# Main body moved behind the Tile context: raw buffers and semaphores, first loads issued inside Tile, semaphores cleared by hand at the end

A Trainium2 kernel in Tile, reviewed for correctness before it was run.

## The reference

~~~python
import numpy as np
def setup_inputs():
    batch, n_heads, seq_t, seq_s, channels = 8, 12, 512, 512, 64
    return {
        "x": np.random.randn(batch, n_heads, seq_t, channels).astype(np.float32),
        "y": np.random.randn(batch, n_heads, seq_s, channels).astype(np.float32),
    }
def reference(x: np.ndarray, y: np.ndarray) -> np.ndarray:
    return np.einsum('bhtc,bhsc->bhts', x, y).astype(np.float32)
import numpy as _np_drawn
_drawn = setup_inputs
def setup_inputs():
    _np_drawn.random.seed(105514959)
    return _drawn()
~~~

## The kernel before

This version passed the check below.

~~~python
from contextlib import ExitStack
import concourse.bass as bass
import concourse.tile as tile
from concourse import bass_utils, mybir
from concourse._compat import with_exitstack
@with_exitstack
def kernel_body(
    ctx: ExitStack,
    tc: tile.TileContext,
    x: bass.AP,
    y: bass.AP,
    out: bass.AP,
):
    nc = tc.nc
    B, H, T, C = x.shape
    _, _, S, _ = y.shape
    P = 128
    G = 16
    Q = P // G
    R = T // Q
    NG = B * H // G
    NH = 2 * NG
    V = G // 4
    K = 8
    E = R // K
    D = 32
    SLOTS = 5
    fp32 = mybir.dt.float32
    bf16 = mybir.dt.bfloat16
    u32 = mybir.dt.uint32
    COPY = mybir.ActivationFunctionType.Copy
    assert C == 2 * D and S == T and R == 2 * D and Q * V == D
    xv = x.rearrange("b h t c -> (b h t c)").rearrange("(g p n) -> g p n", p=P, n=R * C)
    yv = y.rearrange("b h t c -> (b h t c)").rearrange("(g p n) -> g p n", p=P, n=R * C)
    ov = out.rearrange("b h t s -> (b h t s)").rearrange(
        "(o u h q n) -> o h q u n", u=2, h=V, q=Q * E, n=K * S
    )
    sb = ctx.enter_context(tc.tile_pool(name="sb", bufs=1))
    ps = ctx.enter_context(tc.tile_pool(name="ps", bufs=1, space=bass.MemoryType.PSUM))
    slots = [sb.tile([P, K * S], fp32, name=f"slot{i}") for i in range(SLOTS)]
    xks = [sb.tile([P, R, C], bf16, name=f"xk{i}") for i in range(NG - 1)]
    ybs = [[sb.tile([P, R // 2 * D], u32, name=f"yb{h}{i}") for i in range(NG - 1 + h)] for h in range(2)]
    xbs = [sb.tile([P, K * E * D], u32, name=f"xb{half}") for half in range(2)]
    xTs = [sb.tile([P, K * D * E], u32, name=f"xT{i}") for i in range(2)]
    yTs = [sb.tile([P, D * R // 2], u32, name=f"yT{i}") for i in range(2)]
    pms = [ps.tile([P, 4, S], fp32, name=f"pm{i}") for i in range(2)]
    engines = {"act": nc.scalar, "dve": nc.vector, "pool": nc.gpsimd, "pe": nc.tensor, "sp": nc.sync}
    sems, ticks, known, snaps, writer, readers = {}, {}, {e: {} for e in engines}, {}, {}, {}
    def need(name, points):
        best = {}
        for p, v in points:
            if known[name].get(p, 0) < v:
                best[p] = max(best.get(p, 0), v)
        for p, v in list(best.items()):
            if any(snaps[q, w].get(p, 0) >= v for q, w in best.items() if q != p):
                del best[p]
        for p, v in best.items():
            engines[name].wait_ge(sems[p], v)
            known[name][p] = v
            for q, w in snaps[p, v].items():
                known[name][q] = max(known[name].get(q, 0), w)
    def emit(name, make, reads=(), writes=(), dma=None):
        points = [writer[r] for r in (*reads, *writes) if r in writer]
        points += [v for w in writes for v in readers.get(w, ())]
        if name == "pool" and name in ticks:
            points.append((name, ticks[name]))
        need(name, points)
        p, step = (name, 1) if dma is None else (f"dma{dma}", 16)
        if p not in sems:
            sems[p] = tc.alloc_semaphore(p)
        make().then_inc(sems[p], step)
        at = (p, ticks.get(p, 0) + step)
        ticks[p] = at[1]
        snaps[at] = {**known[name], p: at[1]}
        if dma is None:
            snaps[at][name] = at[1]
        for r in reads:
            readers.setdefault(r, []).append(at)
        for w in writes:
            writer[w], readers[w] = at, []
    made_slots, loaded, later, late = [], {}, [], (V * NH - V - 1, V * NH - 1)
    in_front = ["dve", "pool", "dve", "act"]
    def copy(name, dst, src, reads, writes):
        emit(
            name,
            lambda: nc.scalar.activation(dst, src, COPY)
            if name == "act"
            else engines[name].tensor_copy(dst, src),
            reads,
            writes,
        )
    def both(i):
        return [("slot", i, 0), ("slot", i, 1)]
    def slot():
        made_slots.append(len(made_slots) % SLOTS)
        return made_slots[-1]
    def load(n):
        i = loaded[n] = slot()
        emit(
            "sp",
            lambda: nc.sync.dma_start(slots[i], (yv if n % 2 else xv)[n // 2]),
            writes=both(i),
            dma=i,
        )
    def compress(n):
        i = loaded.pop(n)
        g = n // 2
        if n % 2 == 0:
            xk = g % (NG - 1)
            dst = xks[xk].rearrange("p r c -> p (r c)")
            copy("act", dst, slots[i], both(i), [("xk", xk)])
            return
        ys = slots[i].rearrange("p (r c) -> p r c", c=C)
        for half in range(2):
            b = g % (NG - 1 + half)
            yv2 = ybs[half][b].bitcast(bf16).rearrange("p (j c w) -> p j w c", j=R // 2, w=2)
            for ch in range(2):
                copy(
                    in_front[2 * half + ch],
                    yv2[ch * 64:(ch + 1) * 64],
                    ys[half * 64:(half + 1) * 64, :, ch * D:(ch + 1) * D].rearrange(
                        "p (j w) c -> p j w c", w=2
                    ),
                    both(i),
                    [("yb", half, b, ch)],
                )
    def mix(i, name, part):
        g, half = divmod(i, 2)
        ch, u = divmod(part, 2)
        lo = half * 64 + u * D
        xk = g % (NG - 1)
        xv2 = xbs[half].bitcast(bf16).rearrange("p (k e c u) -> p k e c u", k=K, e=E, u=2)
        copy(
            name,
            xv2[part * D:(part + 1) * D, :, :, :, u],
            xks[xk][lo:lo + D, :, ch * D:(ch + 1) * D].rearrange("p (e k) c -> p k e c", k=K),
            [("xk", xk)],
            [("xb", half, part)],
        )
    def transposes(i):
        g, half = divmod(i, 2)
        b = g % (NG - 1 + half)
        emit(
            "dve",
            lambda: nc.vector.transpose(
                xTs[half].rearrange("p (k r e) -> p k e r", k=K, e=E),
                xbs[half].rearrange("p (k e c) -> p k e c", k=K, e=E),
            ),
            [("xb", half, part) for part in range(4)],
            [("xT", half)],
        )
        emit(
            "dve",
            lambda: nc.vector.transpose(
                yTs[half].rearrange("p (r j) -> p j r", r=D),
                ybs[half][b].rearrange("p (j c) -> p j c", c=D),
            ),
            [("yb", half, b, ch) for ch in range(2)],
            [("yT", half)],
        )
    def products(o, k):
        i, h = divmod(o, V)
        xT = xTs[i % 2].bitcast(bf16).rearrange("p (k h m) -> p k h m", k=K, h=V)
        yT = yTs[i % 2].bitcast(bf16)
        for j in range(4):
            last = nc.tensor.matmul(
                pms[k // 4][:, j, :], xT[:, k + j, h, :], yT[:, h * S:(h + 1) * S],
                start=True, stop=True,
            )
        return last
    def by_act(o):
        return o % 3 == 2 or o >= V * NH - V
    def store(o, s):
        i, h = divmod(o, V)
        name = "act" if by_act(o) else "sp"
        emit(
            name,
            lambda: engines[name].dma_start(ov[i, h], slots[s]),
            reads=both(s),
            dma=s,
        )
    def result(o, s):
        ot = slots[s].rearrange("p (r s) -> p r s", s=S)
        for k in range(0, K, 4):
            pm = k // 4
            half = o // V % 2
            emit("pe", lambda: products(o, k), [("xT", half), ("yT", half)], [("pm", pm)])
            copy("dve" if o in late else "act", ot[:, k:k + 4, :], pms[pm], [("pm", pm)], [("slot", s, pm)])
            if k == 0:
                while later:
                    store(*later.pop())
        if by_act(o):
            later.append((o, s))
        else:
            store(o, s)
    def prepare(i):
        if i < NH:
            transposes(i)
        if i + 1 < NH:
            for part in range(4):
                mix(i + 1, "dve", part)
    with tc.tile_critical():
        load(0)
        for half, name in enumerate(("dve", "pool")):
            emit(
                name,
                lambda: engines[name].memset(xbs[half], 0.0),
                writes=[("xb", half, part) for part in range(4)],
            )
        need("sp", [("pool", 1)])
        for g in range(1, SLOTS):
            load(g)
        front = []
        for n in range(2 * NG):
            if n == 11:
                result(3, slot())
            compress(n)
            mix(n // 4, "pool", n % 4)
            if n == 4:
                transposes(0)
            if n < 5:
                load(n + SLOTS)
            elif n in (6, 8):
                load(n // 2 + 7)
            elif n < 10:
                front.append(slot())
            if n > 7 and n < 11:
                result(n - 8, front[n - 8])
            if n == 9:
                transposes(1)
        prepare(2)
        for o in range(V, V * NH):
            result(o, slot())
            if o % V == V - 1:
                prepare(o // V + 2)
        store(*later.pop())
        for i, name in enumerate(("dve", "pool", "dve", "pe", "act")):
            need(name, [(f"dma{i}", ticks[f"dma{i}"])])
_INS = ['x', 'y']
_OUTS = [((8, 12, 512, 512), 'float32')]
def kernel(**inputs):
    import numpy as _np
    import concourse.bacc as _bacc
    import concourse.tile as _tile
    from concourse import mybir as _mybir
    from concourse.bass_utils import run_bass_kernel_spmd as _run
    nc = _bacc.Bacc("TRN2", target_bir_lowering=False, num_devices=1)
    arrays, args = {}, []
    for name in _INS:
        a = _np.ascontiguousarray(inputs[name])
        if a.dtype.kind in "iu":
            a = a.astype(_np.int64)
        arrays[f"in_{name}_dram"] = a
        args.append(nc.dram_tensor(f"in_{name}_dram", a.shape, _mybir.dt.from_np(a.dtype), kind="ExternalInput").ap())
    for i, (shape, dtype) in enumerate(_OUTS):
        dt = _mybir.dt.from_np(_np.dtype(dtype))
        args.append(nc.dram_tensor(f"out_{i}_dram", shape, dt, kind="ExternalOutput").ap())
    with _tile.TileContext(nc) as tc:
        kernel_body(tc, *args)
    r = _run(nc, [arrays], core_ids=[0])
    got = tuple(r.results[0][f"out_{i}_dram"] for i in range(len(_OUTS)))
    return got[0]
~~~

## The change

The change lets Tile schedule only the first five input loads, then closes and compiles the context so that its closing barrier overlaps with those DMAs in flight. The rest of the kernel follows as raw instructions ordered by the kernel's own `need` and `emit` bookkeeping. Buffers, PSUM tensors and semaphores come from `nc`, so they outlive the context. GPSIMD finally waits for all work and clears every semaphore, leaving the last store's until last.

~~~diff
--- before.py
+++ after.py
@@ -34,17 +34,17 @@
     yv = y.rearrange("b h t c -> (b h t c)").rearrange("(g p n) -> g p n", p=P, n=R * C)
     ov = out.rearrange("b h t s -> (b h t s)").rearrange(
         "(o u h q n) -> o h q u n", u=2, h=V, q=Q * E, n=K * S
     )
-    sb = ctx.enter_context(tc.tile_pool(name="sb", bufs=1))
-    ps = ctx.enter_context(tc.tile_pool(name="ps", bufs=1, space=bass.MemoryType.PSUM))
-    slots = [sb.tile([P, K * S], fp32, name=f"slot{i}") for i in range(SLOTS)]
-    xks = [sb.tile([P, R, C], bf16, name=f"xk{i}") for i in range(NG - 1)]
-    ybs = [[sb.tile([P, R // 2 * D], u32, name=f"yb{h}{i}") for i in range(NG - 1 + h)] for h in range(2)]
-    xbs = [sb.tile([P, K * E * D], u32, name=f"xb{half}") for half in range(2)]
-    xTs = [sb.tile([P, K * D * E], u32, name=f"xT{i}") for i in range(2)]
-    yTs = [sb.tile([P, D * R // 2], u32, name=f"yT{i}") for i in range(2)]
-    pms = [ps.tile([P, 4, S], fp32, name=f"pm{i}") for i in range(2)]
+    def buffer(name, width, dtype):
+        return nc.alloc_sbuf_tensor(name, [P, width], dtype)[:, :]
+    slots = [buffer(f"slot{i}", K * S, fp32) for i in range(SLOTS)]
+    xks = [buffer(f"xk{i}", R * C, bf16) for i in range(NG - 1)]
+    ybs = [[buffer(f"yb{h}{i}", R // 2 * D, u32) for i in range(NG - 1 + h)] for h in range(2)]
+    xbs = [buffer(f"xb{half}", K * E * D, u32) for half in range(2)]
+    xTs = [buffer(f"xT{i}", K * D * E, u32) for i in range(2)]
+    yTs = [buffer(f"yT{i}", D * R // 2, u32) for i in range(2)]
+    pms = [nc.alloc_psum_tensor(f"pm{i}", [P, 4, S], fp32)[:, :, :] for i in range(2)]
     engines = {"act": nc.scalar, "dve": nc.vector, "pool": nc.gpsimd, "pe": nc.tensor, "sp": nc.sync}
     sems, ticks, known, snaps, writer, readers = {}, {}, {e: {} for e in engines}, {}, {}, {}
     def need(name, points):
         best = {}
@@ -66,9 +66,9 @@
             points.append((name, ticks[name]))
         need(name, points)
         p, step = (name, 1) if dma is None else (f"dma{dma}", 16)
         if p not in sems:
-            sems[p] = tc.alloc_semaphore(p)
+            sems[p] = nc.alloc_semaphore(p)
         make().then_inc(sems[p], step)
         at = (p, ticks.get(p, 0) + step)
         ticks[p] = at[1]
         snaps[at] = {**known[name], p: at[1]}
@@ -106,10 +106,9 @@
         i = loaded.pop(n)
         g = n // 2
         if n % 2 == 0:
             xk = g % (NG - 1)
-            dst = xks[xk].rearrange("p r c -> p (r c)")
-            copy("act", dst, slots[i], both(i), [("xk", xk)])
+            copy("act", xks[xk], slots[i], both(i), [("xk", xk)])
             return
         ys = slots[i].rearrange("p (r c) -> p r c", c=C)
         for half in range(2):
             b = g % (NG - 1 + half)
@@ -132,9 +131,9 @@
         xv2 = xbs[half].bitcast(bf16).rearrange("p (k e c u) -> p k e c u", k=K, e=E, u=2)
         copy(
             name,
             xv2[part * D:(part + 1) * D, :, :, :, u],
-            xks[xk][lo:lo + D, :, ch * D:(ch + 1) * D].rearrange("p (e k) c -> p k e c", k=K),
+            xks[xk].rearrange("p (e k c) -> p k e c", e=E, k=K)[lo:lo + D, :, :, ch * D:(ch + 1) * D],
             [("xk", xk)],
             [("xb", half, part)],
         )
     def transposes(i):
@@ -199,44 +198,50 @@
         if i + 1 < NH:
             for part in range(4):
                 mix(i + 1, "dve", part)
     with tc.tile_critical():
-        load(0)
-        for half, name in enumerate(("dve", "pool")):
-            emit(
-                name,
-                lambda: engines[name].memset(xbs[half], 0.0),
-                writes=[("xb", half, part) for part in range(4)],
-            )
-        need("sp", [("pool", 1)])
-        for g in range(1, SLOTS):
-            load(g)
-        front = []
-        for n in range(2 * NG):
-            if n == 11:
-                result(3, slot())
-            compress(n)
-            mix(n // 4, "pool", n % 4)
-            if n == 4:
-                transposes(0)
-            if n < 5:
-                load(n + SLOTS)
-            elif n in (6, 8):
-                load(n // 2 + 7)
-            elif n < 10:
-                front.append(slot())
-            if n > 7 and n < 11:
-                result(n - 8, front[n - 8])
-            if n == 9:
-                transposes(1)
-        prepare(2)
-        for o in range(V, V * NH):
-            result(o, slot())
-            if o % V == V - 1:
-                prepare(o // V + 2)
-        store(*later.pop())
-        for i, name in enumerate(("dve", "pool", "dve", "pe", "act")):
-            need(name, [(f"dma{i}", ticks[f"dma{i}"])])
+        for n in range(SLOTS):
+            load(n)
+    tc.close()
+    tc.compile()
+    for half, name in enumerate(("dve", "pool")):
+        emit(
+            name,
+            lambda: engines[name].memset(xbs[half], 0.0),
+            writes=[("xb", half, part) for part in range(4)],
+        )
+    front = []
+    for n in range(2 * NG):
+        if n == 11:
+            result(3, slot())
+        compress(n)
+        mix(n // 4, "pool", n % 4)
+        if n == 4:
+            transposes(0)
+        if n < 5:
+            load(n + SLOTS)
+        elif n in (6, 8):
+            load(n // 2 + 7)
+        elif n < 10:
+            front.append(slot())
+        if n > 7 and n < 11:
+            result(n - 8, front[n - 8])
+        if n == 9:
+            transposes(1)
+    prepare(2)
+    for o in range(V, V * NH):
+        result(o, slot())
+        if o % V == V - 1:
+            prepare(o // V + 2)
+    store(*later.pop())
+    emit("act", nc.scalar.nop)
+    last = f"dma{made_slots[-1]}"
+    others = [p for p in sems if p != last]
+    need("pool", [(p, ticks[p]) for p in others])
+    for p in others:
+        nc.gpsimd.sem_clear(sems[p])
+    need("pool", [(last, ticks[last])])
+    nc.gpsimd.sem_clear(sems[last])
 _INS = ['x', 'y']
 _OUTS = [((8, 12, 512, 512), 'float32')]
 def kernel(**inputs):
     import numpy as _np
~~~

## The check

The check is the build for the chip, then a run in the instruction-level simulator with its race detector on. The run must end, and the outputs must be finite and agree with the reference within bounds. The ways it can end:

A. it passes
B. a data race: two accesses to the same memory (SBUF, PSUM or DRAM) that nothing orders, a PSUM bank conflict among them
C. a semaphore race: a wait that different increments can meet, or an increment or clear that is not ordered with a wait and can change what the wait sees
D. deadlock or hang: instructions wait on each other for ever, whether the build finds the cycle, the simulator stops, or the run times out
E. NaN or inf turns up in an output or on the way
F. wrong values: finite, but they differ from the reference by more than the check allows
G. a read of memory that was never written or still holds another tile's data, or an access out of bounds
H. the build refuses the kernel: no space, an operand or instruction that the hardware rules do not allow, or a check of the builder such as low-precision accumulation
I. the chip stops the program with an error

## The review, before the run

**Teardown clears (highest risk).** GPSIMD clears every semaphore, so each clear must follow every increment of that semaphore and every wait on it.
- Slots are handed out in rotation. There are 12 loads and 48 results, 60 in all, so results 43 to 47 take slots 0 to 4 and `last` is `dma4`.
- ScalarE's final work is the store of 46, the store of 47, then `emit("act", nc.scalar.nop)`. The store of 47 waits for the last VectorE copy, because 47 is in `late`. That copy waited for the last matmul group.
- GPSIMD's wait on the nop's tick therefore covers ScalarE, VectorE and TensorE, including their earlier waits. `need` may prune the direct `dve`, `pe` and `pool` waits, but `snaps` still holds the order transitively.
- SP has no tick of its own. Its last instruction is the store of 43 (43 % 3 = 1, and 43 < 44), which is the final use of `dma0`. GPSIMD waits for that, so SP has passed all its waits.
- `dma1` to `dma3` end with ScalarE stores and are waited for. `dma4` is waited for separately and cleared last. All output has landed by then.

**The nop's increment.** The Trainium skill (PSUM page) says a nop's increment can fire while earlier engine instructions are still running. Here ScalarE's last activation is the second copy of result 46. The store of 46 waits on `act` for that copy before it issues, and the nop comes later in the same queue. The nop cannot satisfy a wait meant for an activation.

**Loads crossing the context boundary.** The five loads use `dma0` to `dma4`, now from `nc.alloc_semaphore`, so they do not belong to the context being closed. `ticks`, `writer` and `snaps` persist in Python, so `compress` still waits for 16 on the right semaphore. Each slot has one DMA in flight at a time: a store waits for the copies, and the next writer waits for the store.

**Dropped wait.** `need("sp", [("pool", 1)])` only delayed loads. Loads and the `xbs` memsets share no memory, and `mix` still waits for the memsets through `("xb", half, part)`.

**Space.** SBUF per partition is 80 KiB slots, 40 xk, 44 yb, 16 xb, 16 xT and 8 yT, or 204 KiB. The SBUF page gives about 208 KiB usable, and the earlier version used the same sizes. PSUM is two 8 KiB tensors: banks 0–3 and 4–7.

**Layouts.** `"p (e k c) -> p k e c"` on the flat 4096-element row gives r = e·K + k and c = 64, the same as slicing the old `[P, R, C]` tile. The flat `xks[xk]` destination matches `slots[i]`. Bitcasts and the other views are unchanged.

**PSUM order and initialisation.** Each matmul fills its own bank with `start=True, stop=True`. `("pm", pm)` orders TensorE against the evacuating copy in both directions. `xbs` is zeroed, and other buffers are fully written before they are read.

**Deadlock.** Per-engine order after the loads is unchanged. Every wait names a tick already emitted, and the final waits use totals that are all produced.

**Numerics.** The bf16 products and fp32 PSUM are the same as in the passing version.

**Least trusted place.** `tc.close()` and `tc.compile()` are called inside the caller's `with _tile.TileContext(nc) as tc:`, whose exit then runs on an already compiled context. The exit must not schedule again, and Tile's tail must leave the semaphores allocated afterwards clean. The kernel's code alone cannot confirm this. The move to `nc` allocation and the careful teardown suggest it was designed for.

Chances: A 0.70, B 0.04, C 0.09, D 0.03, E 0.005, F 0.015, G 0.02, H 0.09, I 0.01.

Forecast: A

## The result

The version passed the check. It also gave the right result on a Trainium2 chip.

## An earlier try

An earlier version of this change failed with a semaphore race:

~~~text
SemaphoreRace: Pool (I-1134) clears semaphore 105:dve from 77 to 0 and is not ordered after Activation (I-1124)'s wait for it >= 77, which this update can make false again: on hardware the wait may pass before that, after it, or never.
~~~

From that version to this one:

~~~diff
--- before.py
+++ after.py
@@ -233,6 +233,7 @@
         if o % V == V - 1:
             prepare(o // V + 2)
     store(*later.pop())
+    emit("act", nc.scalar.nop)
     last = f"dma{made_slots[-1]}"
     others = [p for p in sems if p != last]
     need("pool", [(p, ticks[p]) for p in others])
~~~

## Which parts matter

Each of these was run through the same check:

- the change without its part at lines 38 to 46 (from `sb = ctx.enter_context(tc.tile_pool(name="sb", bufs=1))`) of the kernel before: was refused by the build ("FailWithoutRetryException: tile pool 'sb' is still open when its TileContext ends; release it before the context ends (for a tc.tile(), call free() on the tile) /   line 264, in kernel: kernel_body(tc, *args) /   line 204, in kernel_body: tc.close()")
- the change without its part at lines 70 to 70 (from `sems[p] = tc.alloc_semaphore(p)`) of the kernel before: was refused by the build ("AssertionError: alloc_semaphore: the TileContext is not open (not entered, or already closed) — the semaphore would never be freed /   line 264, in kernel: kernel_body(tc, *args) /   line 207, in kernel_body: emit(")
- the change without its part at lines 203 to 238 (from `load(0)`) of the kernel before: passed the check

## Why

**The end of the kernel decides it.** V·NH is 4·12 = 48, so result 47 is the last. It is in `late`, so VectorE makes both its copies, and `by_act(47)` puts its store on ScalarE.

VectorE's increments can be counted:
- 1 memset;
- 12 compress copies (two for each of 6 odd `n`);
- 24 transposes;
- 36 mixes (`prepare(2)` to `prepare(10)`);
- 4 copies, for results 43 and 47.

The sum is 77. The store of 47 therefore makes ScalarE wait for `dve` >= 77, on the last increment VectorE gives.

The kernel takes 60 slots (12 loads and 48 results), so result 47 gets slot 4 and `last` is `dma4`. GPSIMD waits for everything in `others`, clears those semaphores, and only then waits for `dma4`. Without the added line, the completion of store 47 is thus checked after `dve` is already cleared. Every other wait in `others` can be met while ScalarE has yet to see `dve` at 77. GPSIMD and ScalarE both wait on the same last tick, and nothing orders the clear after ScalarE's wait. The earlier try failed exactly so: "clears semaphore 105:dve from 77 to 0 and is not ordered after Activation (I-1124)'s wait for it >= 77".

`emit("act", nc.scalar.nop)` closes the gap. It stands behind that wait in ScalarE's program and increments `act`. `need("pool", [(p, ticks[p]) for p in others])` then requires the new `act` total, which cannot be reached until ScalarE has passed its `dve` wait. The snapshot of the nop carries `dve` 77 and what that implies, so pruning direct waits loses no order.

**The other waits were already covered.** Store 46 waits for ScalarE's last copy, but its completion is on `dma3`, which is in `others`. SP's last instruction is the store of 43 on `dma0`, also in `others`, so SP's waits are past. TensorE's and VectorE's waits precede tick 77. Only store 47 had its completion held back until after the clears. Clearing `dma4` comes last, after its full total.

**Crossing the end of the context.** A pool still open at the end of the context, or a semaphore allocated from it afterwards, is refused here. With the `sb` and `ps` pools kept, the build stopped at `tc.close()`: "tile pool 'sb' is still open when its TileContext ends". With `tc.alloc_semaphore(p)` kept, it stopped at a later `emit`: "the TileContext is not open". Buffers and semaphores from `nc` avoid both.

The five first loads increment `dma0` to `dma4`. `ticks`, `writer` and `snaps` stay in Python, so `compress` still waits for 16 on the right one. The pass shows that the end of the context neither loses nor resets these counts.

**Reuse of slots and PSUM.** A copy into `("slot", s, pm)` waits for the earlier store, recorded as a reader. `[("pm", pm)]` makes TensorE wait for the evacuating copy. The dropped `need("sp", [("pool", 1)])` guarded no memory shared by loads and memsets.

**Not settled.** With the old body kept inside `tc.tile_critical()`, on the new buffers and semaphores, the check passed. That body has no clears, so the check does not demand clears in that form. The moved body without its clears was not run, nor was waiting for `dma4` before the first clear. How the `with` statement's exit treats a context already closed and compiled is not shown beyond the fact that it works.

## On a chip

This version also gave the right result on a Trainium2 chip. Whether a second execution starts from the cleared semaphores as intended is shown by nothing above. The nop is sound even though the Trainium skill's PSUM page says a nop's increment can precede completion of earlier engine work, because ScalarE has already waited, for the store of 46, until its last copy completed, and what the nop then has to show is that ScalarE passed a wait; this rests on that page and the code.

## The review in hindsight

The review was right, and the deciding step was the line "GPSIMD's wait on the nop's tick therefore covers ScalarE, VectorE and TensorE, including their earlier waits". It treated a wait as something a clear must follow, in addition to the increments, and it traced the store of 47 back to the last VectorE copy. The earlier try failed on that very wait.

It also showed why an early nop increment does no harm here: the store of 46 has already waited for ScalarE's last copy.

It did not spell out why the nop is needed: `dma4`, the completion of store 47, is awaited only after the other clears. Its closing remark that the teardown "suggest it was designed for" is no evidence about `tc.close()`; the pass and the two refused builds are.

## What to carry to other kernels

When a kernel clears its own semaphores, list every wait on each one as well as every increment, and find what tells the clearing engine that each waiter has passed. Waiting for the semaphore's final value does not show that another engine waiting for the same value has seen it; look for an increment placed behind that engine's last wait, as the nop is here, and check that it cannot fire before that wait is passed. Look hardest at the instruction whose completion is deliberately checked last. When code moves past the end of a Tile context, check that no pool is still open at that end and that no semaphore is allocated from the context afterwards: two builds here were refused for these.
